# Reworking the quarter-size seven-product GEMMs to wide two-part matmuls: activation layout, PSUM bank plan, product order and the placement of one modulation load per head

A Trainium2 kernel in Tile, reviewed for correctness before it was run.

## The reference

~~~python
import jax
import jax.numpy as jnp
from jax import lax
import numpy as np
D_MODEL = 1024
BATCH = 1
SEQ = 512
DEPTH = 1
SB_HEADS = 16
SB_HEAD_DIM = 64
SB_WIDTH = SB_HEADS * SB_HEAD_DIM
RET_HEADS = 4
RET_QK_DIM = 256
RET_V_DIM = 2 * RET_QK_DIM
RET_QK_WIDTH = RET_HEADS * RET_QK_DIM
RET_V_WIDTH = RET_HEADS * RET_V_DIM
N_BRANCH = 2
BLOCK = 128
D_FF = -(-8 * D_MODEL // (3 * 256)) * 256
ROPE_BASE = 10000.0
EPS = 1e-6
N_MOD = 6
IN_SPLITS = (SB_WIDTH, 2 * SB_WIDTH, 3 * SB_WIDTH,
             3 * SB_WIDTH + RET_QK_WIDTH,
             3 * SB_WIDTH + 2 * RET_QK_WIDTH,
             3 * SB_WIDTH + 2 * RET_QK_WIDTH + RET_V_WIDTH,
             3 * SB_WIDTH + 2 * RET_QK_WIDTH + 2 * RET_V_WIDTH)
IN_WIDTH = 3 * SB_WIDTH + 2 * RET_QK_WIDTH + 2 * RET_V_WIDTH + N_BRANCH * D_MODEL
kernel_name = 'hybrid_stickbreaking_retention_block'
def rmsnorm(t, g):
    tf = t.astype(jnp.float32)
    y = tf * lax.rsqrt(jnp.mean(tf * tf, axis=-1, keepdims=True) + EPS)
    return (y * g.astype(jnp.float32)).astype(t.dtype)
def head_rmsnorm(t):
    tf = t.astype(jnp.float32)
    return (tf * lax.rsqrt(jnp.mean(tf * tf, axis=-1, keepdims=True) + EPS)).astype(t.dtype)
def modulate(h, shift, scale):
    return h * (1.0 + scale[:, None, :]) + shift[:, None, :]
def rotary(t):
    s, d = t.shape[1], t.shape[-1]
    inv_freq = ROPE_BASE ** (-jnp.arange(0, d, 2, dtype=jnp.float32) / d)
    ang = jnp.arange(s, dtype=jnp.float32)[:, None] * inv_freq[None, :]
    cos = jnp.cos(ang)[None, :, None, :]
    sin = jnp.sin(ang)[None, :, None, :]
    t1, t2 = jnp.split(t.astype(jnp.float32), 2, axis=-1)
    return jnp.concatenate([t1 * cos - t2 * sin, t1 * sin + t2 * cos], axis=-1).astype(t.dtype)
def stick_breaking_attention(q, k, v):
    s_len = q.shape[2]
    scale = SB_HEAD_DIM ** -0.5
    outs = []
    for i in range(s_len // BLOCK):
        end = (i + 1) * BLOCK
        qb = q[:, :, i * BLOCK:end]
        kb = k[:, :, :end]
        vb = v[:, :, :end]
        z = jnp.einsum('bhtd,bhsd->bhts', qb, kb).astype(jnp.float32) * scale
        t_pos = i * BLOCK + jnp.arange(BLOCK)
        s_pos = jnp.arange(end)
        mask = s_pos[None, :] < t_pos[:, None]
        log_1m_beta = jnp.where(mask, jax.nn.log_sigmoid(-z), 0.0)
        after = lax.cumsum(log_1m_beta, axis=3, reverse=True) - log_1m_beta
        log_a = jax.nn.log_sigmoid(z) + after
        a = jnp.where(mask, jnp.exp(log_a), 0.0)
        outs.append(jnp.einsum('bhts,bhsd->bhtd', a.astype(v.dtype), vb))
    return jnp.concatenate(outs, axis=2)
def retention(q, k, v):
    out_dtype = v.dtype
    q = q.astype(jnp.float32)
    k = k.astype(jnp.float32)
    v = v.astype(jnp.float32)
    b, h, s_len, dk = q.shape
    dv = v.shape[-1]
    n_chunks = s_len // BLOCK
    log_gamma = jnp.log(1.0 - 2.0 ** (-5.0 - jnp.arange(h, dtype=jnp.float32)))
    idx = jnp.arange(BLOCK, dtype=jnp.float32)
    diff = idx[:, None] - idx[None, :]
    decay_mask = jnp.where(diff >= 0, jnp.exp(jnp.maximum(diff, 0.0) * log_gamma[:, None, None]), 0.0)
    query_decay = jnp.exp((idx + 1.0) * log_gamma[:, None])
    key_decay = jnp.exp((BLOCK - 1.0 - idx) * log_gamma[:, None])
    chunk_decay = jnp.exp(BLOCK * log_gamma)
    qc = q.reshape(b, h, n_chunks, BLOCK, dk)
    kc = k.reshape(b, h, n_chunks, BLOCK, dk)
    vc = v.reshape(b, h, n_chunks, BLOCK, dv)
    scores = jnp.einsum('bhncd,bhnmd->bhncm', qc, kc) * decay_mask[None, :, None]
    intra = jnp.einsum('bhncm,bhnme->bhnce', scores, vc)
    k_dec = kc * key_decay[None, :, None, :, None]
    def step(state, xs):
        q_i, k_i, v_i = xs
        cross = jnp.einsum('bhcd,bhde->bhce', q_i, state) * query_decay[None, :, :, None]
        state = state * chunk_decay[None, :, None, None] + jnp.einsum('bhcd,bhce->bhde', k_i, v_i)
        return state, cross
    xs = (jnp.moveaxis(qc, 2, 0), jnp.moveaxis(k_dec, 2, 0), jnp.moveaxis(vc, 2, 0))
    init = jnp.zeros((b, h, dk, dv), jnp.float32)
    _, cross = lax.scan(step, init, xs)
    out = intra + jnp.moveaxis(cross, 0, 2)
    return out.reshape(b, h, s_len, dv).astype(out_dtype)
def setup_inputs(seed: int = 0) -> dict:
    key = jax.random.key(seed)
    ks = jax.random.split(key, 14)
    def nrm(k, shape, fan_in):
        return jax.random.normal(k, shape, jnp.float32) * (fan_in ** -0.5)
    x = jax.random.normal(ks[0], (BATCH, SEQ, D_MODEL), jnp.float32)
    c = jax.random.normal(ks[1], (BATCH, D_MODEL), jnp.float32)
    w_ada = nrm(ks[2], (DEPTH, D_MODEL, N_MOD * D_MODEL), D_MODEL)
    b_ada = 0.02 * jax.random.normal(ks[3], (DEPTH, N_MOD * D_MODEL), jnp.float32)
    g_norm1 = 1.0 + 0.02 * jax.random.normal(ks[4], (DEPTH, D_MODEL), jnp.float32)
    w_in = nrm(ks[5], (DEPTH, D_MODEL, IN_WIDTH), D_MODEL)
    b_branch = 0.02 * jax.random.normal(ks[6], (DEPTH, N_BRANCH * D_MODEL), jnp.float32)
    w_proj_sb = nrm(ks[7], (DEPTH, SB_WIDTH, D_MODEL), SB_WIDTH)
    w_proj_ret = nrm(ks[8], (DEPTH, RET_V_WIDTH, D_MODEL), RET_V_WIDTH)
    w_out = nrm(ks[9], (DEPTH, D_MODEL, D_MODEL), D_MODEL)
    g_norm2 = 1.0 + 0.02 * jax.random.normal(ks[10], (DEPTH, D_MODEL), jnp.float32)
    w_ffn_in = nrm(ks[11], (DEPTH, D_MODEL, 2 * D_FF), D_MODEL)
    w_ffn_out = nrm(ks[12], (DEPTH, D_FF, D_MODEL), D_FF)
    g_final = 1.0 + 0.02 * jax.random.normal(ks[13], (D_MODEL,), jnp.float32)
    return {'x': x, 'c': c, 'w_ada': w_ada, 'b_ada': b_ada, 'g_norm1': g_norm1,
            'w_in': w_in, 'b_branch': b_branch, 'w_proj_sb': w_proj_sb,
            'w_proj_ret': w_proj_ret, 'w_out': w_out, 'g_norm2': g_norm2,
            'w_ffn_in': w_ffn_in, 'w_ffn_out': w_ffn_out, 'g_final': g_final}
def reference(x, c, w_ada, b_ada, g_norm1, w_in, b_branch, w_proj_sb, w_proj_ret,
              w_out, g_norm2, w_ffn_in, w_ffn_out, g_final):
    b, s_len, _ = x.shape
    c_act = jax.nn.silu(c)
    for l in range(DEPTH):
        mod = jnp.einsum('bd,de->be', c_act, w_ada[l]) + b_ada[l]
        shift1, scale1, gate1, shift2, scale2, gate2 = jnp.split(mod, N_MOD, axis=-1)
        hmix = modulate(rmsnorm(x, g_norm1[l]), shift1, scale1)
        proj = jnp.einsum('bsd,de->bse', hmix, w_in[l])
        sb_q, sb_k, sb_v, r_q, r_k, r_v, r_g, br = jnp.split(proj, IN_SPLITS, axis=-1)
        def sb_heads(t):
            return t.reshape(b, s_len, SB_HEADS, SB_HEAD_DIM).transpose(0, 2, 1, 3)
        o_sb = stick_breaking_attention(sb_heads(sb_q), sb_heads(sb_k), sb_heads(sb_v))
        o_sb = o_sb.transpose(0, 2, 1, 3).reshape(b, s_len, SB_WIDTH)
        rq = rotary(r_q.reshape(b, s_len, RET_HEADS, RET_QK_DIM))
        rk = rotary(r_k.reshape(b, s_len, RET_HEADS, RET_QK_DIM)) * (RET_QK_DIM ** -0.5)
        rv = r_v.reshape(b, s_len, RET_HEADS, RET_V_DIM)
        o_ret = retention(rq.transpose(0, 2, 1, 3), rk.transpose(0, 2, 1, 3), rv.transpose(0, 2, 1, 3))
        o_ret = head_rmsnorm(o_ret.transpose(0, 2, 1, 3)).reshape(b, s_len, RET_V_WIDTH)
        o_ret = jax.nn.silu(r_g) * o_ret
        g_sb, g_ret = jnp.split(jax.nn.sigmoid(br + b_branch[l]), N_BRANCH, axis=-1)
        merged = (g_sb * jnp.einsum('bse,ed->bsd', o_sb, w_proj_sb[l])
                  + g_ret * jnp.einsum('bse,ed->bsd', o_ret, w_proj_ret[l]))
        x = x + gate1[:, None, :] * jnp.einsum('bsd,de->bse', merged, w_out[l])
        hffn = modulate(rmsnorm(x, g_norm2[l]), shift2, scale2)
        a, u = jnp.split(jnp.einsum('bsd,df->bsf', hffn, w_ffn_in[l]), 2, axis=-1)
        x = x + gate2[:, None, :] * jnp.einsum('bsf,fd->bsd', jax.nn.silu(a) * u, w_ffn_out[l])
    return rmsnorm(x, g_final)
_drawn_inputs = setup_inputs
def setup_inputs(seed=0):
    import zlib
    import numpy as np
    out = dict(_drawn_inputs(seed))
    spreads = {}
    factors = {'g_norm1': 4.474, 'b_branch': 8.0, 'g_norm2': 4.448, 'g_final': 2.784}
    for name, (base, spread) in spreads.items():
        noise = np.random.default_rng([zlib.crc32(name.encode()), seed]).standard_normal(out[name].shape)
        drawn = base * np.exp(spread * noise) if base else spread * noise
        out[name] = jnp.asarray(drawn.astype(out[name].dtype))
    for name, factor in factors.items():
        out[name] = (out[name] * factor).astype(out[name].dtype)
    return out
~~~

## The kernel before

This version passed the check below.

Parts that the change does not touch are left out, as marked.

~~~python
from contextlib import ExitStack, nullcontext
import numpy as np
import concourse.bacc as _bacc
import concourse.bass as bass
import concourse.tile as tile
from concourse import mybir
from concourse._compat import with_exitstack
from concourse.bass_utils import run_bass_kernel_spmd
F32 = mybir.dt.float32
F32R = mybir.dt.float32r
I32 = mybir.dt.int32
AF = mybir.ActivationFunctionType
ALU = mybir.AluOpType
PSUM = bass.MemoryType.PSUM
DRAM = bass.MemoryType.DRAM
P = 128
D = 1024
S = 512
KT = D // P
SBH = 16
HD = 64
RH = 4
RK = 256
RV = 512
DFF = 2816
NF = DFF // P
EPS = 1e-6
WCOLS = 1024
C_Q, C_K, C_V = 0, 1024, 2048
C_RQ, C_RK, C_RV, C_RG, C_BR = 3072, 4096, 5120, 7168, 9216
PE_SHIFT = (0,)
FF_CHUNKS = ((0, 1), (1, 2), (3, 2), (5, 2), (7, 2), (9, 2))
def weight_plan():
    plan = []
    def add(key, src, r0, nk, cols):
        plan.append((key, src, r0, nk, cols))
    def rng(a, n):
# ... lines 38 to 73 left out
BUFS = dict(raw=3, araw=2, whi=4, wlo=4, h=8, q=8, v=4, s=8, qp=2, o=8, t=7, ps=4, z=3, av=1, sm=12)
PLAN = weight_plan()
WIDX = {e[0]: n for n, e in enumerate(PLAN)}
ADA = (
# ... lines 78 to 83 left out
GEO = ((0, 0, 0, 512), (1, 0, 128, 384), (2, 0, 256, 256), (2, 256, 384, 128))
SEG = ((0, 1, 384, 896), (1, 2, 0, 0), (2, 1, 0, 512), (3, 0, 0, 0))
TGEO = ((0, 0), (1, 0), (2, 0), (1, 384))
TBANKW = (512, 512, 256)
# ... lines 88 to 97 left out
):
    nc = tc.nc
    cpool = ctx.enter_context(tc.tile_pool(name="cpool", bufs=1))
    wpool = ctx.enter_context(tc.tile_pool(name="wpool", bufs=1))
    apool = ctx.enter_context(tc.tile_pool(name="apool", bufs=1))
    pspool = ctx.enter_context(tc.tile_pool(name="pspool", bufs=8, space=PSUM))
    dpool = ctx.enter_context(tc.tile_pool(name="dpool", bufs=1, space=DRAM))
    uid = [0]
    def nm(s):
        uid[0] += 1
        return f"{s}_{uid[0]}"
    def ps():
        return pspool.tile([P, S], F32, tag="ps", bufs=BUFS["ps"], name=nm("ps"))
    def psa():
        return pspool.tile([P, S], F32, tag="av", bufs=BUFS["av"], name=nm("av"))
    def psz():
        return pspool.tile([P, S], F32, tag="z", bufs=BUFS["z"], name=nm("z"))
    def pair(tag):
        return apool.tile([P, 2, S], F32R, tag=tag, bufs=BUFS[tag], name=nm(tag))
    def tmp():
        return apool.tile([P, S], F32, tag="t", bufs=BUFS["t"], name=nm("t"))
    def otile():
        return apool.tile([P, S], F32, tag="o", bufs=BUFS["o"], name=nm("o"))
    def small(n, dt=F32):
        return cpool.tile([P, n], dt, tag=f"sm{n}{dt}", bufs=BUFS["sm"], name=nm("sm"))
    def f(ap):
        return ap.bitcast(F32)
    NCON = P + 48
    con = cpool.tile([P, NCON], F32, name="con")
    def table(src):
        t = wpool.tile([P, WCOLS], F32, tag="wlo", bufs=BUFS["wlo"], name=nm("table"))
        nc.sync.dma_start(t[:, : src.shape[1]], src)
        return t
    sm = cpool.tile([P, SM_N], F32, name="sm")
    cact = wpool.tile([P, D], F32, tag="whi", bufs=BUFS["whi"], name="cact")
    nc.sync.dma_start(sm, smalls)
    xpairs = [apool.tile([P, 2 * S], F32, tag="q", bufs=BUFS["q"], name=nm("x")) for _ in range(KT // 2)]
# ... lines 135 to 141 left out
    ones = cpool.tile([P, P], F32, name="ones")
    nc.vector.memset(ones, 1.0)
    eps = cpool.tile([P, 1], F32, name="eps")
    nc.vector.memset(eps, EPS)
    eps8 = cpool.tile([P, 1], F32, name="eps8")
    nc.vector.memset(eps8, D // P * EPS)
    shifts = cpool.tile([P, KT], F32, name="shifts")
# ... lines 149 to 151 left out
    mod = cpool.tile([P, 48], F32, name="mod")
    ccol, g1b = mod[:, 0:KT], mod[:, KT : 2 * KT]
    negones = cpool.tile([P, P], F32R, name="negones")
    nc.vector.tensor_scalar_mul(negones, ones, -1.0)
    def load_raw(src, n, tag="raw"):
        raw = wpool.tile([P, WCOLS], F32, tag=tag, bufs=BUFS[tag], name=nm(tag))
        nc.sync.dma_start(raw[:, :n], src[:, :n])
        return raw
    def split(dst_hi, dst_lo, src, scale=1.0, eng=None):
        nc.scalar.activation(dst_hi, src, AF.Copy, scale=scale)
        if isinstance(scale, float) and scale == 1.0:
# ... lines 163 to 168 left out
    def weight(key, adding=False):
# ... lines 170 to 174 left out
        hi = wpool.tile([P, WCOLS], F32R, tag="whi", bufs=BUFS["whi"], name=nm("whi"))
        lo = wpool.tile([P, WCOLS], F32R, tag="wlo", bufs=BUFS["wlo"], name=nm("wlo"))
# ... lines 177 to 182 left out
        return v(hi), v(lo)
    def mm(o, lhs, rhs, start, stop):
        return nc.tensor.matmul(o, lhs, rhs, start=start, stop=stop, skip_group_check=True).ins
    def mm3(o, lh, ll, rh, rl, start, stop):
        mm(o, lh, rh, start, False)
        mm(o, lh, rl, False, False)
        return mm(o, ll, rh, False, stop)
    def gemm(o, w, acts, start=True, stop=True, t0=0, t1=S, ks=None):
        hi, lo = w
        n = len(acts)
# ... lines 193 to 199 left out
    def ada_raw(n, tag):
        raws = []
        for half in range(2):
            raw = (apool if tag == "s" else wpool).tile([P, D], F32, tag=tag, bufs=BUFS[tag], name=nm(tag))
# ... lines 204 to 219 left out
    def sumsq(x, acc, eng=None):
# ... lines 221 to 225 left out
        return acc
    def colsum(o, sq, first=True, last=True):
        for b in range(4):
            mm(o[:, b : b + 1], sq[:, b * P : (b + 1) * P], ones[:, 0:1],
# ... lines 230 to 256 left out
    HALVES = (slice(0, 256), slice(256, 512))
# ... lines 258 to 271 left out
    PI = range(2)
    last_diag = [None]
    def bcast(yc, o=None):
        y, cst = yc
        o = o or psz()
        for b in range(4):
            dg = cpool.tile([P, P], F32, tag="diag", bufs=3, name=nm("diag"))
# ... lines 279 to 294 left out
    def ada_load(n):
        res = {}
        for half in (1, 0) if n == 0 else (0, 1):
            raw = apool.tile([P, D], F32, tag="s", bufs=BUFS["s"], name=nm("sraw"))
# ... lines 299 to 301 left out
    def start_weight(kt):
        raw = load_raw(wp[WIDX[("start", kt)]], WCOLS)
        hi = wpool.tile([P, WCOLS], F32R, tag="whi", bufs=BUFS["whi"], name=nm("whi"))
        lo = wpool.tile([P, WCOLS], F32R, tag="wlo", bufs=BUFS["wlo"], name=nm("wlo"))
# ... lines 306 to 341 left out
    ALL = slice(0, S)
# ... lines 343 to 355 left out
    with tc.manual_schedule(engines={nc.vector.engine, nc.scalar.engine, nc.tensor.engine}):
# ... lines 357 to 415 left out
        QK, GATES = range(4), range(4, 8)
# ... lines 417 to 574 left out
    def ret_scores(h, qk):
# ... lines 576 to 578 left out
        for j in (3, 2, 1, 0):
            bank, c, t0, w = GEO[j]
            js = slice(j * P, (j + 1) * P)
            for n, (q, k) in enumerate(((q1, k1), (q2, k2))):
                mm3(z[bank][:, c : c + w], k[:, 0, js], k[:, 1, js], q[:, 0, t0:S], q[:, 1, t0:S],
                    n == 0 and j != 2, n == 1)
        for j in (3, 2, 1, 0):
            bank, c, t0, w = GEO[j]
            if bank not in st:
                st[bank] = pair("s")
            hl = st[bank]
            split(hl[:, 0, c : c + w], hl[:, 1, c : c + w], z[bank][:, c : c + w],
                  gk[:, h * 4 + j : h * 4 + j + 1])
        for bank, c, _, _ in reversed(GEO):
# ... lines 593 to 601 left out
    def ret_out(h, st, vt):
        banks = [psz(), psz(), psz(), psa()]
        ssq = small(4)
        for b, o in enumerate(banks):
            for j in range(b + 1):
                bank, c, t0, _ = GEO[j]
                at = c + b * P - t0
                x, y = (st[bank][:, i, at : at + P] for i in range(2))
                mm(o, x, vt[j][:, 0, :], j == 0, False)
                mm(o, x, vt[j][:, 1, :], False, False)
                mm(o, y, vt[j][:, 0, :], False, j == b)
            nc.scalar.activation(tmp(), o, AF.Square, accum_out=ssq[:, b : b + 1])
        return banks, ret_scale(h, ssq)
    def ret_gate(h, banks, y, sgs, between=lambda: None):
        for b, (o, sg) in enumerate(zip(banks, sgs)):
            nc.vector.scalar_tensor_tensor(sg, o, y[:, b : b + 1], sg, op0=ALU.mult, op1=ALU.mult)
        ys = []
        for e, o in enumerate((psz(), psz(), psz(), psa())):
            for b, sg in enumerate(sgs):
                nc.tensor.transpose(o[:, b * P : (b + 1) * P], sg[:, e * P : (e + 1) * P], ident)
            hl = pair("s")
            last_ys[0] = split(hl[:, 0, :], hl[:, 1, :], o).ins
            ys.append(hl)
            between()
        return ys
    spill = dpool.tile([8, P, S], F32, name="spill")
    gspill = dpool.tile([8, P, S], F32, name="gspill")
    qkspill = dpool.tile([2, P, 2 * S], F32, name="qkspill")
    vspill = dpool.tile([8, P, 2, S], F32, name="vspill")
    def ret_proj(h, ys, before=lambda i: None):
        for i in range(4):
            before(i)
            with tc.issue_after(last_ys[0]) if h == 3 and i > 1 else nullcontext():
                hi, lo = weight(("pr", h, i))
            for c in range(2):
                o = ps()
                gemm(o, (hi[:, :, c * P : (c + 1) * P], lo[:, :, c * P : (c + 1) * P]), ys)
                t = otile()
                nc.scalar.activation(t, o, AF.Copy)
                if h == 0:
                    nc.sync.dma_start(spill[2 * i + c], t)
                else:
                    nc.gpsimd.dma_start(spill[2 * i + c], t, accum_op=ALU.add)
    def gate(i):
        o = ps()
        gemm(o, weight(("br", i)), hs)
        two = wpool.tile([P, WCOLS], F32, tag="araw", bufs=BUFS["araw"], name=nm("g"))
        g = two[:, :S]
        nc.scalar.activation(g, o, AF.Sigmoid, bias=sm[:, SM_BB + i : SM_BB + i + 1])
        return g, two[:, S:]
    def ret_mix(d):
        g, r = gate(8 + d)
        nc.gpsimd.dma_start(r, spill[d])
        late_mixes.append((d, g, r))
    late_mixes = []
    def ret_mixed():
        while late_mixes:
            d, g, r = late_mixes.pop()
            nc.vector.tensor_mul(g, g, r)
            nc.gpsimd.dma_start(spill[d], g)
    gains2 = []
    later = list(range(8, 24))
    def ada_early(tag="araw"):
        n = later.pop(0)
        return n, ada_raw(n, tag)
    def ada_kept(n, sh, sc):
        if 12 <= n < 20:
            j = n - 12
            gains2.append((gain(sc, sm[:, SM_G2 + j : SM_G2 + j + 1]), sh))
    def ada_after(ins, loaded=None):
        with tc.issue_after(ins.ins):
            n, raws = loaded or ada_early()
            ada_kept(n, *ada(n, raws))
    halved = []
    def ada_half(ins):
        with tc.issue_after(ins.ins):
            if not halved:
                n, raws = ada_early()
                halved.append((n, raws, ada_column(raws[0], ADA[n][0])))
            else:
                n, raws, col = halved.pop()
                ada_kept(n, col, ada_column(raws[1], ADA[n][1]))
    def quarter(tag):
        return pair(tag).rearrange("p a b -> p (a b)")
    def tiles(t):
        return t.rearrange("p (k c) -> p k c", k=4)
    def raw_quarter(tag):
        return apool.tile([P, 2 * S], F32, tag=tag, bufs=BUFS[tag], name=nm(tag))
    def wtile(tag):
        if tag in ("s", "h", "q", "v"):
            return quarter(tag)
        return wpool.tile([P, WCOLS], F32R, tag=tag, bufs=BUFS[tag], name=nm(tag))
    def low_dma(src, hi, lo):
        nc.scalar.activation(lo, f(hi), AF.Copy, scale=-1.0)
        nc.gpsimd.dma_start(lo, src.bitcast(F32R), accum_op=ALU.add)
        return hi, lo
    def split_dma(src, hi, lo):
        return low_dma(src, high(src, hi), lo)
    def high(t, hi):
        nc.scalar.activation(hi, t, AF.Copy)
        return hi
    def low(t, hi, lo):
        last_low[0] = nc.vector.tensor_sub(lo, t, f(hi))
        return hi, lo
    def sv_acts():
        def part_of(lo, kh, th):
            return [hs[4 * kh + k][:, lo, th * 256 : th * 256 + 256] for k in range(4)]
        acts = {}
        for key, kh, th in (("A11", 0, 0), ("A12", 1, 0), ("A22", 1, 1)):
            acts[key] = part_of(0, kh, th), part_of(1, kh, th)
        def part_h(kh, th):
            return [(ts[4 * kh + k][:, th * 256 : th * 256 + 256], shift(4 * kh + k)) for k in range(4)]
        def shift(n):
            return shifts[:, n : n + 1]
        def parts(t, tag):
            n = 2 if tag == "o" else 4
            his, los = [], []
            for k in range(0, 4, n):
                hi, lo = (
                    apool.tile([P, n * 256], F32R, tag=tag, bufs=BUFS[tag], name=nm(tag)) for _ in range(2)
                )
                src = t[:, k * 256 : (k + n) * 256]
                nc.scalar.activation(hi, src, AF.Copy)
                nc.vector.tensor_sub(lo, src, f(hi))
                his += [hi[:, i * 256 : i * 256 + 256] for i in range(n)]
                los += [lo[:, i * 256 : i * 256 + 256] for i in range(n)]
            return his, los
        def s_sum(dst, x, sc, y, op0, op1):
            for k in range(4):
                d = slice(k * 256, k * 256 + 256)
                u, v = (t[:, d] if hasattr(t, "shape") else t[k][0] for t in (x, y))
                nc.vector.scalar_tensor_tensor(dst[:, d], u, sc[k], v, op0=op0, op1=op1)
        a11, a12, a21, a22 = part_h(0, 0), part_h(1, 0), part_h(0, 1), part_h(1, 1)
        low_k = [shift(k) for k in range(4)]
        high_k = [shift(4 + k) for k in range(4)]
        yield acts
        t, s3 = raw_quarter("s"), raw_quarter("s")
        both = cpool.tile([P, 4], F32, name="both")
        nc.vector.tensor_add(both, shifts[:, 0:4], shifts[:, 4:8])
        s_sum(t, a21, [both[:, k : k + 1] for k in range(4)], a22, ALU.add, ALU.add)
        yield
        acts["S1"] = parts(t, "q")
        s_sum(t, t, low_k, a11, ALU.subtract, ALU.subtract)
        yield
        acts["S2"] = parts(t, "q")
        yield
        for k in range(4):
            nc.vector.tensor_sub(s3[:, k * 256 : k * 256 + 256], a11[k][0], a21[k][0])
        yield
        acts["S3"] = parts(s3, "qp")
        s_sum(t, a12, high_k, t, ALU.add, ALU.subtract)
        yield
        acts["S4"] = parts(t, "o")
        yield
    def sv_raw(name, half, c, piece, tag):
        if tag == "s":
            r = raw_quarter(tag)
        else:
            r = wpool.tile([P, WCOLS], F32, tag=tag, bufs=BUFS[tag], name=nm(tag))
        nc.sync.dma_start(r, wp[WIDX[name, half, c, piece]])
        return r
    def sv_parts(raw, dma=False, tags=("whi", "wlo")):
        hi, lo = wtile(tags[0]), wtile(tags[1])
        return split_dma(raw, hi, lo) if dma else low(raw, high(raw, hi), lo)
    BANKS, HALF = (lambda t: t[2]), (lambda t: (t[0], t[2]))
    def sv_product(key, pieces, banks=None, order=None, first=False, only=lambda n, b: True):
        ah, al = sacts[key]
        first = first or banks is None
        banks = banks or [ps(), ps()]
        steps = [(n, k, b) for n in PI for k in PI for b in PI if only(n, b)]
        for n, k, b in sorted(steps, key=order or (lambda t: 0)):
            hi, lo = pieces[n]
            o = banks[b]
            wh, wl = (t[:, k * 512 : k * 512 + 512] for t in (hi, lo))
            c = slice(b * P, b * P + P)
            x, y = ah[2 * n + k][:, c], al[2 * n + k][:, c]
            mm(o, x, wh, first and n == 0 and k == 0, False)
            mm(o, x, wl, False, False)
            last_mm[0] = mm(o, y, wh, False, n == 1 and k == 1)
        return banks
    vts = {}
    def sv_store(n, hc, srcs):
        for g in range(2):
            vt = vts[2 * hc + g, n] = pair("v" if hc == 0 else "s")
            for b in range(2):
                t4 = vt[:, b, :].rearrange("p (r s d) -> p r s d", r=2, s=4)
                src = srcs[b][:, g * 256 : g * 256 + 256].rearrange("p (r s d) -> p r s d", r=2, s=2)
                split(t4[:, :, 0:4:3, :], t4[:, :, 1:3, :], src)
            if hc:
                nc.gpsimd.dma_start(vspill[2 * g + n], f(vt))
    rvts, rsgs = {}, {}
    def rv_store(n, hc, srcs):
        for b in range(2):
            if hc:
                sg = srcs[b]
                nc.scalar.activation(sg, sg, AF.Silu)
                rsgs[2 * n + b] = sg
            else:
                vt = rvts[2 * n + b] = pair("v")
                split(vt[:, 0, :], vt[:, 1, :], srcs[b])
    def sub(a, b, out):
        for x, y, o in zip(a, b, out):
            nc.vector.tensor_sub(o, x, y)
    def copied(z, us):
        for t, o in zip(us, z):
            nc.scalar.activation(t, o, AF.Copy)
        return us
    def seven_last(name, h, gate, store, early):
        b11 = [sv_raw(name, 0, 0, n, "s") for n in PI]
        b12 = [sv_raw(name, 0, 1, n, "araw") for n in PI]
        w1 = [sv_parts(r) for r in b11]
        x = [ps(), ps()]
        late = lambda n, b: n == b == 1
        sv_product("A11", w1, x, BANKS, first=True, only=lambda n, b: not late(n, b))
        ys = gate()
        sv_product("A11", w1, x, first=True, only=late)
        b22 = []
        ret_proj(h, ys, lambda i: b22.extend(sv_raw(name, 1, 1, n, "s") for n in PI) if i == 2 else None)
        b21 = [sv_raw(name, 1, 0, n, "raw") for n in PI]
        with tc.issue_after(last_ys[0]):
            sub(b12, b11, b11)
        sub(b22, b12, b12)
        sub(b22, b11, b22)
        z = copied(x, [ps(), ps()])
        w5 = [sv_parts(t) for t in b11]
        loaded = [ada_early("s") for _ in range(early)]
        def dots():
            if loaded:
                ada_after(last_low[0], loaded.pop(0))
        w6 = [sv_parts(t) for t in b22]
        v = sv_product("S1", w5, [psz(), psz()], first=True)
        w2 = [sv_parts(r) for r in b21]
        sub(b21, b22, b21)
# ... lines 835 to 839 left out
        dots()
        b22 = [sv_raw(name, 1, 1, n, "s") for n in PI]
        store(0, 0, sv_product("A12", w2, x))
        w3 = [sv_parts(r) for r in b22]
        for t, o in zip(c22, sv_product("S3", w7, z)):
            nc.vector.tensor_add(t, t, o)
        w4 = [sv_parts(t) for t in b21]
        next(soon)
        store(1, 1, c22)
        for t, o in zip(u2, sv_product("S4", w3, v)):
            nc.vector.tensor_add(t, t, o)
        store(0, 1, u2)
        store(1, 0, sv_product("A22", w4, z))
        dots()
    def seven(name, h, gate, store, scores=lambda: None, outs=lambda: None, early=3,
              turn=lambda: None, fill=None):
        w1, w2, b11, b12, b21, b22 = ([] for _ in range(6))
        def ahead(i):
            if i:
                turn()
            if i == 0 and not b11:
                b11.extend(sv_raw(name, 0, 0, n, "s") for n in PI)
                b12.extend(sv_raw(name, 0, 1, n, "araw") for n in PI)
            elif i == 1 and not w1:
                for n, r in enumerate(b11):
                    if fill:
                        w1.append(low_dma(wp[WIDX[name, 0, 0, n]], high(r, wtile("v")), wtile("v")))
                    else:
                        w1.append(sv_parts(r, False, "vv"))
            elif i == 2:
                b22.extend(sv_raw(name, 1, 1, n, "s") for n in PI)
            elif i == 3:
                sub(b12, b11, b11)
        if gate:
            ys = gate()
            ret_proj(h, ys, ahead)
            b21.extend(sv_raw(name, 1, 0, n, "raw") for n in PI)
        else:
            ahead(0)
            ahead(1)
            def differences():
                b21.extend(sv_raw(name, 1, 0, n, "raw") for n in PI)
                ahead(3)
                w2.extend(sv_parts(r, False) for r in b21)
# ... lines 884 to 890 left out
        turn()
        x = sv_product("A11", w1, order=BANKS)
        z = copied(x, [ps() for _ in PI])
        w2 = w2 or [sv_parts(r) for r in b21]
        loaded = [ada_early("s") for _ in range(early)]
        w6 = [sv_parts(t) for t in b22]
        sub(b21, b22, b21)
# ... lines 898 to 900 left out
        store(0, 0, a12)
        w5 = [sv_parts(t) for t in b11]
        def dots():
            if loaded:
                ada_after(last_low[0], loaded.pop(0))
        dots()
        sv_product("S2", w6, z)
        u2 = copied(z, [tmp() for _ in PI])
        w7 = [sv_parts(t) for t in b12]
        dots()
        v = sv_product("S1", w5)
        b22 = [sv_raw(name, 1, 1, n, "s") for n in PI]
        w4 = [sv_parts(t) for t in b21]
        if fill:
            fill("last")
        dots()
        sv_product("S3", w7, z)
        c22 = copied(z, [tmp() for _ in PI])
        with tc.issue_after(last_mm[0]):
            scores()
        for t, o in zip(c22, v):
            nc.vector.tensor_add(t, t, o)
        store(1, 1, c22)
        w3 = [sv_parts(t) for t in b22]
        store(1, 0, sv_product("A22", w4, z))
        outs()
        for t, o in zip(u2, sv_product("S4", w3, v)):
            nc.vector.tensor_add(t, t, o)
        store(0, 1, u2)
    def quarter_product(key, w, o, first=False):
        hi, lo = (tiles(t) for t in w)
        ah, al = sacts[key]
        for i in PI:
            c, oc = slice(i * P, i * P + P), o[:, i * 256 : i * 256 + 256]
            for k in range(4):
                ins = mm3(oc, hi[:, k, c], lo[:, k, c], ah[k], al[k],
                          first and i == 0 and k == 0, i == 1 and k == 3)
        return ins
    def quarters(key, between, late, biases=(None, None), begun=False):
        def load(half, c, tag):
            r = wpool.tile([P, WCOLS], F32, tag=tag, bufs=BUFS[tag], name=nm(tag))
            nc.sync.dma_start(r, wp[WIDX[(*key, half, c)]])
            return r
        def turned(t):
            return t.rearrange("p (f h c) -> p h f c", f=2, h=2)
        def as_two(o):
            return o.rearrange("p (f c) -> p f c", f=2)
        def take(out, o, bias):
            if bias is None:
                return nc.scalar.activation(out, as_two(o), AF.Copy)
            for f_ in PI:
                nc.scalar.activation(out[:, f_], as_two(o)[:, f_], AF.Identity, bias=bias[f_])
        b11, b12 = (load(0, c, "araw") for c in PI)
        b21, b22 = (load(1, c, "raw") for c in PI)
        w1 = sv_parts(b11)
        if begun:
            yield
        nc.vector.tensor_sub(b11, b12, b11)
        w5 = sv_parts(b11)
        nc.vector.tensor_sub(b11, b22, b11)
        x, z, v = ps(), ps(), ps()
        quarter_product("A11", w1, x, True)
        nc.scalar.activation(z, x, AF.Copy)
        quarter_product("S1", w5, v, True)
        w6 = sv_parts(b11)
        nc.vector.tensor_sub(b12, b22, b12)
        w3 = sv_parts(b22)
        if not late:
            between()
        p5 = tmp()
        nc.scalar.activation(p5, v, AF.Copy)
        quarter_product("S2", w6, z)
        w7 = sv_parts(b12)
        out1, out2 = raw_quarter("s"), raw_quarter("s")
        t1, t2 = turned(out1), turned(out2)
        take(t2[:, 0], z, biases[1])
        ins = quarter_product("S4", w3, v)
        nc.vector.tensor_add(t2[:, 0], t2[:, 0], as_two(v))
        if late:
            with tc.issue_after(ins), tc.issue_after(last_low[0].ins):
                between()
        w2 = sv_parts(b21)
        nc.vector.tensor_sub(b21, b21, b11)
        quarter_product("S3", w7, z)
        take(t2[:, 1], z, biases[1])
        nc.vector.tensor_add(t2[:, 1], t2[:, 1], as_two(p5))
        w4 = sv_parts(b21)
        quarter_product("A12", w2, x)
        take(t1[:, 0], x, biases[0])
        yield out2
        quarter_product("A22", w4, z)
        take(t1[:, 1], z, biases[0])
        yield out1
    def ret_qk(h, between):
        k, q = quarters(("qk", h), between, True)
        res = {}
        def turn(n):
            t = (q, k)[n // 2]
            res[n] = rotary_half(t[:, 0:S], t[:, S:], n % 2)
        return res, [lambda n=n: turn(n) for n in (2, 3, 0, 1)]
    def gate_bias(i):
        return sm[:, SM_BB + i : SM_BB + i + 1]
    def gate_store(d, t):
        nc.sync.dma_start(gspill[d : d + 2].rearrange("k p c -> p k c"), t.rearrange("p (k c) -> p k c", k=2))
    def gate_out(d, banks):
        t = raw_quarter("s")
        for n, o in enumerate(banks):
            nc.scalar.activation(t[:, n * S : n * S + S], o, AF.Identity, bias=gate_bias(d + n))
        gate_store(d, t)
    def qk_out(p, banks):
        t = raw_quarter("s")
        for n, o in enumerate(banks):
            nc.scalar.activation(t[:, n * S : n * S + S], o, AF.Copy, scale=(0.125, 1.0)[n])
        nc.sync.dma_start(qkspill[p], t)
    def qk_load(p):
        kt_ = pair("q")
        for hf in PI:
            qt = pair("q")
            rows = qkspill[p, hf * HD : hf * HD + HD]
# ... lines 1020 to 1024 left out
    def qk_split(p):
        for h in (2 * p, 2 * p + 1):
            qt, k = sbq[h], sbk[h]
            split(qt[:, 0, :], qt[:, 1, :], f(qt[:, 1, :]))
            hi = apool.tile([P, S], F32R, tag="t", bufs=BUFS["t"], name=nm("t"))
            nc.scalar.activation(hi, f(k), AF.Copy)
            nc.vector.tensor_sub(k[HD:P], f(k[HD:P]), f(hi[HD:P]))
            nc.scalar.activation(k[0:HD], f(k[0:HD]), AF.Copy)
    def gate_pair(d, ws):
        banks = [ps(), ps()]
        for o, w in zip(banks, ws):
            gemm(o, w, hs)
        gate_out(d, banks)
    ws, rest = ([weight(("br", i)) for i in two] for two in ((4, 5), (6, 7)))
    for d in PI:
        qk_out(d, g_ps[2 * d : 2 * d + 2])
    qk = rotary(*qk_ps[:2]) + rotary(*qk_ps[2:])
    steps = sv_acts()
    sacts = next(steps)
    def some(n):
        for _ in range(n):
            next(steps)
    def fill(differences):
        if differences is None:
            return some(2)
        if differences == "last":
            return some(1)
        gate_pair(4, ws)
        some(3)
        differences()
        gate_pair(6, rest)
    st, outs = {}, []
    seven(("vg", 0), 0, None, rv_store, lambda: st.update(ret_scores(0, qk)), lambda: outs.extend(ret_out(0, st, [rvts[b] for b in range(4)])),
          early=1, fill=fill)
    sgs = [rsgs[b] for b in range(4)]
    for h in range(3):
        ys = []
        qk, turns = ret_qk(h + 1, lambda: ys.extend(ret_gate(h, *outs, sgs)))
        st, outs = {}, []
        def turn():
            if turns:
                turns.pop(0)()
        vt = lambda: [rvts[b] for b in range(4)]
        ada_after(last_low[0])
        seven(("vg", h + 1), h, lambda: ys, rv_store, lambda: st.update(ret_scores(h + 1, [qk[n] for n in range(4)])),
              lambda: outs.extend(ret_out(h + 1, st, vt())), early=3 if h else 3, turn=turn)
        sgs = [rsgs[b] for b in range(4)]
    table_load = []
    def last_gate():
        ys = ret_gate(3, *outs, sgs)
        table_load.append(sigmoid_tables())
        return ys
    qk_load(0)
    soon = quarters(("bg",), lambda: (qk_split(0), qk_load(1)), False,
                    [[gate_bias(2 * c + n) for n in PI] for c in PI], True)
    seven_last("sv", 3, last_gate, sv_store, 2)
    act_table = table_load[0]
    diag = table(consts[:, NCON + 2 * S :])
    stick_sets = sticks()
    def sb_v(g):
        sbv[g] = [pair("v") for _ in PI]
        for n, vt in enumerate(sbv[g]):
            nc.sync.dma_start(f(vt), vspill[2 * (g - 2) + n])
    sbv.update({g: [vts[g, n] for n in PI] for g in PI})
    mixes = [(ret_mix, d) for d in range(8)]
    def mix(n):
        for _ in range(n):
            fn, d = mixes.pop(0)
            fn(d)
    gate_store(2, next(soon))
# ... lines 1095 to 1098 left out
    def heads(h):
        with tc.issue_after(act_table.ins):
            ins = act_table
            if h:
                if h % 8 == 1 and h > 8:
                    sb_v(2)
                    sb_v(3)
                avs, ins = sb_turn(*fronts.pop(h - 1))
            if h < 16:
                fronts[h] = sb_front(h)
                with nullcontext() if h else tc.issue_after(last_low[0].ins):
                    sb_scan(*fronts[h])
            with tc.issue_after(ins.ins):
                sb_sums()
                ret_mixed()
            if h:
                if h % 2:
                    o_sb[h // 2] = otile()
                due.append(lambda: sb_out(h - 1, avs))
    for h in range(17):
        heads(h)
# ... lines 1120 to 1128 left out
        else:
            qp = sb_q(p)
            mix(h in (0,))
    acts = []
    for j in range(8):
        hl = pair("q" if j < 4 else "s")
        split(hl[:, 0, :], hl[:, 1, :], o_sb[j])
        acts.append(hl)
    ms = []
    for d in range(8):
        o = ps()
        gemm(o, weight(("ps", d)), acts)
        r, t = tmp(), tmp()
        nc.gpsimd.dma_start(r, spill[d])
# ... lines 1143 to 1145 left out
        nc.vector.tensor_add(t, t, r)
        hl = pair("h")
        ins = split(hl[:, 0, :], hl[:, 1, :], t)
        ms.append(hl)
        if later:
            ada_after(ins)
    def half_colsum(sq, half):
        o = psz()
        for b in range(2):
            c = half.start + b * P
            mm(o[:, b : b + 1], sq[:, c : c + P], ones[:, 0:1], b == 0, b == 1)
        return o
    def half_scale(o, then=lambda: None):
# ... lines 1159 to 1163 left out
        for b in range(2):
            dg = cpool.tile([P, P], F32, tag="diag", bufs=3, name=nm("diag"))
            nc.vector.tensor_scalar(dg, ident, y[:, b : b + 1], cst, op0=ALU.mult, op1=ALU.mult)
            dgs.append(dg)
        return dgs
    def half_bcast(dgs):
        r = psz()
        for b in range(2):
            mm(r[:, b * P : (b + 1) * P], ones, dgs[b], b == 0, b == 1)
        return r[:, 0:256]
    def half_rms(sq, half):
        return half_bcast(half_scale(half_colsum(sq, half)))
    x1 = [None] * 8
    def residual(d, o, gcol, hv=slice(0, S)):
        return nc.vector.scalar_tensor_tensor(
            x1[d][:, hv], o[:, hv], mod[:, gcol + d : gcol + d + 1], x1[d][:, hv],
# ... lines 1180 to 1185 left out
    def parted(t):
        return t.rearrange("p (k h c) -> p k h c", k=2, h=2)
    def high7(key, src, tags):
        acts7[key] = two = [quarter(t) for t in tags]
        for n, t in enumerate(two):
            ins = nc.scalar.activation(
                parted(t)[:, :, 0, :], src[:, n * S : n * S + S].rearrange("p (k c) -> p k c", k=2), AF.Copy
            )
        return ins.ins
    def low7(key, src, halves=(0, 1)):
        for n in halves:
            t = parted(acts7[key][n])
# ... lines 1198 to 1200 left out
        return ins.ins
    def act7(key, k):
        t = acts7[key][k // 2]
        c = k % 2 * S
        return t[:, c : c + 256], t[:, c + 256 : c + S], t[:, c : c + S]
    WIDE, LOWD = 2, (2,)
    ready = {}
    raws_of, sums_of = {}, {}
    def load_ff(p, half, c, tag):
# ... lines 1210 to 1213 left out
        r = wpool.tile([P, WCOLS], F32, tag=tag, bufs=BUFS[tag], name=nm(tag))
        nc.sync.dma_start(r, wp[WIDX["ff", p, half, c]])
        return r
    SUM = {5: ((0, 1), (0, 0)), 6: ((1, 1), 5), 4: ((1, 0), 6), 7: ((1, 1), (0, 1))}
# ... lines 1218 to 1262 left out
    SEVEN = {1: "A11", 2: "A12", 3: "S4", 4: "A22", 5: "S1", 6: "S2", 7: "S3"}
    part = {}
    def product(p, n, o, first, last, at=None, then=None, late=None):
        hi, lo = (tiles(t) for t in ready.pop((p, n)))
        ah, al, _ = zip(*(act7(SEVEN[n], k) for k in range(4)))
# ... lines 1268 to 1281 left out
        if late:
# ... lines 1283 to 1288 left out
            return ins
    def wide_product(p, n, banks, first, last):
        hi, lo = (tiles(t) for t in ready.pop((p, n)))
        for i, o in enumerate(banks):
# ... lines 1293 to 1403 left out
    NP, NC, AHEAD = NF // 2, len(FF_CHUNKS), 4
    chunk_of = {p: c for c, (p0, n) in enumerate(FF_CHUNKS) for p in range(p0, p0 + n)}
    ff_acts = {c: [] for c in range(NC)}
    FIRST = [(0, 1), (0, 2), (1, 1), (0, 4), (1, 2), (0, 6), (0, 5), (0, 7)]
# ... lines 1408 to 1454 left out
    with tc.manual_schedule(engines={nc.vector.engine, nc.scalar.engine, nc.tensor.engine}):
# ... lines 1456 to 1461 left out
        def add_square(sq, hv):
            nc.vector.tensor_add(acc[:, hv], acc[:, hv], sq)
        def scaled(m, kh, ks, hv, r):
            for k in ks:
                a, sh = gains2[4 * kh + k]
# ... lines 1467 to 1608 left out
    FULL, LAST = range(3), range(3, 8)
# ... lines 1610 to 1617 left out
    with tc.manual_schedule(engines={nc.vector.engine, nc.scalar.engine, nc.tensor.engine}):
# ... lines 1619 to 1626 left out
        gfh = cpool.tile([P, P], F32, tag="diag", bufs=3, name=nm("gfh"))[:, 0:8]
# ... lines 1628 to 1634 left out
        fin = {
            (hv.start, half): wpool.tile([P, WCOLS], F32, tag=tag, bufs=BUFS[tag], name=nm("fin"))
# ... lines 1637 to 1642 left out
        def norm(d):
            two = fin[0, d // 4][:, d % 4 * 256 : (d % 4 + 2) * 256].rearrange("p (k t) -> p k t", k=2)
            nc.vector.tensor_mul(two, two, r[:, h0].unsqueeze(1).to_broadcast([P, 2, 256]))
            nc.sync.dma_start(columns[d * P : (d + 2) * P, :].rearrange("(k p) t -> p k t", k=2), two)
        def row_sums(o, sq, first=False, last=False):
            for b in range(2):
                mm(o[:, b : b + 1], sq[:, b * P : (b + 1) * P], ones[:, 0:1], first and b == 0, last and b == 1)
# ... lines 1650 to 1769 left out
def kernel(**inputs):
# ... lines 1771 to 1773 left out
    aps = [nc.dram_tensor(n, a.shape, mybir.dt.from_np(a.dtype), kind="ExternalInput").ap()
           for n, a in ins.items()]
    o = nc.dram_tensor("out_0_dram", (D, S), F32, kind="ExternalOutput").ap()
# ... lines 1777 to 1784 left out
~~~

## The change

The activation parts are stored with high and low halves side by side, so one 512-column matmul multiplies a high weight block by both at once, and only the low-weight term needs a second, 256-column matmul. `quarters` now keeps its P1 chain in two wide banks per output pair, saves one P1 bank in `out1`, and folds the two bank halves together in `take`. The products that must stay separate use the narrow form. The modulation dot that stood before each head's `seven` is loaded at the end of the previous `seven` and run early in `quarters`.

~~~diff
--- before.py
+++ after.py
@@ -703,30 +703,28 @@
     def low(t, hi, lo):
         last_low[0] = nc.vector.tensor_sub(lo, t, f(hi))
         return hi, lo
     def sv_acts():
-        def part_of(lo, kh, th):
-            return [hs[4 * kh + k][:, lo, th * 256 : th * 256 + 256] for k in range(4)]
+        def as_acts(both):
+            return [t[:, 0, :] for t in both], [t[:, 1, :] for t in both], both
         acts = {}
         for key, kh, th in (("A11", 0, 0), ("A12", 1, 0), ("A22", 1, 1)):
-            acts[key] = part_of(0, kh, th), part_of(1, kh, th)
+            acts[key] = as_acts([hs[4 * kh + k][:, :, th * 256 : th * 256 + 256] for k in range(4)])
         def part_h(kh, th):
             return [(ts[4 * kh + k][:, th * 256 : th * 256 + 256], shift(4 * kh + k)) for k in range(4)]
         def shift(n):
             return shifts[:, n : n + 1]
         def parts(t, tag):
-            n = 2 if tag == "o" else 4
-            his, los = [], []
+            n = 1 if tag == "o" else 2
+            both = []
             for k in range(0, 4, n):
-                hi, lo = (
-                    apool.tile([P, n * 256], F32R, tag=tag, bufs=BUFS[tag], name=nm(tag)) for _ in range(2)
-                )
-                src = t[:, k * 256 : (k + n) * 256]
-                nc.scalar.activation(hi, src, AF.Copy)
-                nc.vector.tensor_sub(lo, src, f(hi))
-                his += [hi[:, i * 256 : i * 256 + 256] for i in range(n)]
-                los += [lo[:, i * 256 : i * 256 + 256] for i in range(n)]
-            return his, los
+                hl = apool.tile([P, n * S], F32R, tag=tag, bufs=BUFS[tag], name=nm(tag))
+                hl = hl.rearrange("p (k h c) -> p k h c", k=n, h=2)
+                src = t[:, k * 256 : (k + n) * 256].rearrange("p (k c) -> p k c", k=n)
+                nc.scalar.activation(hl[:, :, 0, :], src, AF.Copy)
+                nc.vector.tensor_sub(hl[:, :, 1, :], src, f(hl[:, :, 0, :]))
+                both += [hl[:, i] for i in range(n)]
+            return as_acts(both)
         def s_sum(dst, x, sc, y, op0, op1):
             for k in range(4):
                 d = slice(k * 256, k * 256 + 256)
                 u, v = (t[:, d] if hasattr(t, "shape") else t[k][0] for t in (x, y))
@@ -764,9 +762,9 @@
         hi, lo = wtile(tags[0]), wtile(tags[1])
         return split_dma(raw, hi, lo) if dma else low(raw, high(raw, hi), lo)
     BANKS, HALF = (lambda t: t[2]), (lambda t: (t[0], t[2]))
     def sv_product(key, pieces, banks=None, order=None, first=False, only=lambda n, b: True):
-        ah, al = sacts[key]
+        ah, al, _ = sacts[key]
         first = first or banks is None
         banks = banks or [ps(), ps()]
         steps = [(n, k, b) for n in PI for k in PI for b in PI if only(n, b)]
         for n, k, b in sorted(steps, key=order or (lambda t: 0)):
@@ -788,9 +786,9 @@
                 src = srcs[b][:, g * 256 : g * 256 + 256].rearrange("p (r s d) -> p r s d", r=2, s=2)
                 split(t4[:, :, 0:4:3, :], t4[:, :, 1:3, :], src)
             if hc:
                 nc.gpsimd.dma_start(vspill[2 * g + n], f(vt))
-    rvts, rsgs = {}, {}
+    rvts, rsgs, kept_ada = {}, {}, []
     def rv_store(n, hc, srcs):
         for b in range(2):
             if hc:
                 sg = srcs[b]
@@ -913,8 +911,10 @@
         w4 = [sv_parts(t) for t in b21]
         if fill:
             fill("last")
         dots()
+        if name[1] < 3:
+            kept_ada.append(ada_early("s"))
         sv_product("S3", w7, z)
         c22 = copied(z, [tmp() for _ in PI])
         with tc.issue_after(last_mm[0]):
             scores()
@@ -926,11 +926,23 @@
         outs()
         for t, o in zip(u2, sv_product("S4", w3, v)):
             nc.vector.tensor_add(t, t, o)
         store(0, 1, u2)
-    def quarter_product(key, w, o, first=False):
+    def as_two(o):
+        return o.rearrange("p (f c) -> p f c", f=2)
+    def quarter_product(key, w, banks, first=False):
         hi, lo = (tiles(t) for t in w)
-        ah, al = sacts[key]
+        ah, _, both = sacts[key]
+        for i, o in enumerate(banks):
+            c = slice(i * P, i * P + P)
+            for k in range(4):
+                mm(as_two(o), hi[:, k, c], both[k], first and k == 0, False)
+            for k in range(4):
+                ins = mm(o[:, 256:S], lo[:, k, c], ah[k], False, k == 3)
+        return ins
+    def narrow_product(key, w, o, first=False):
+        hi, lo = (tiles(t) for t in w)
+        ah, al, _ = sacts[key]
         for i in PI:
             c, oc = slice(i * P, i * P + P), o[:, i * 256 : i * 256 + 256]
             for k in range(4):
                 ins = mm3(oc, hi[:, k, c], lo[:, k, c], ah[k], al[k],
@@ -942,27 +954,35 @@
             nc.sync.dma_start(r, wp[WIDX[(*key, half, c)]])
             return r
         def turned(t):
             return t.rearrange("p (f h c) -> p h f c", f=2, h=2)
-        def as_two(o):
-            return o.rearrange("p (f c) -> p f c", f=2)
-        def take(out, o, bias):
-            if bias is None:
-                return nc.scalar.activation(out, as_two(o), AF.Copy)
-            for f_ in PI:
-                nc.scalar.activation(out[:, f_], as_two(o)[:, f_], AF.Identity, bias=bias[f_])
+        def take(out, banks, bias=None):
+            for n, o in enumerate(banks):
+                if bias is None:
+                    nc.scalar.activation(out[:, n], o[:, 0:256], AF.Copy)
+                else:
+                    nc.scalar.activation(out[:, n], o[:, 0:256], AF.Identity, bias=bias[n])
+                nc.vector.tensor_add(out[:, n], out[:, n], o[:, 256:S])
+        def parts_added(half, c, r):
+            hi = high(r, wtile("whi"))
+            return low_dma(wp[WIDX[(*key, half, c)]], hi, wtile("wlo"))
         b11, b12 = (load(0, c, "araw") for c in PI)
         b21, b22 = (load(1, c, "raw") for c in PI)
         w1 = sv_parts(b11)
         if begun:
             yield
         nc.vector.tensor_sub(b11, b12, b11)
         w5 = sv_parts(b11)
         nc.vector.tensor_sub(b11, b22, b11)
-        x, z, v = ps(), ps(), ps()
-        quarter_product("A11", w1, x, True)
-        nc.scalar.activation(z, x, AF.Copy)
-        quarter_product("S1", w5, v, True)
+        if kept_ada:
+            ada_after(last_low[0], kept_ada.pop())
+        z, x = [ps(), ps()], [ps(), ps()]
+        v = x[0]
+        quarter_product("A11", w1, z, True)
+        out1 = raw_quarter("s")
+        nc.scalar.activation(out1[:, 0:S], z[0], AF.Copy)
+        nc.scalar.activation(x[1], z[1], AF.Copy)
+        narrow_product("S1", w5, v, True)
         w6 = sv_parts(b11)
         nc.vector.tensor_sub(b12, b22, b12)
         w3 = sv_parts(b22)
         if not late:
@@ -970,12 +990,12 @@
         p5 = tmp()
         nc.scalar.activation(p5, v, AF.Copy)
         quarter_product("S2", w6, z)
         w7 = sv_parts(b12)
-        out1, out2 = raw_quarter("s"), raw_quarter("s")
+        out2 = raw_quarter("s")
         t1, t2 = turned(out1), turned(out2)
         take(t2[:, 0], z, biases[1])
-        ins = quarter_product("S4", w3, v)
+        ins = narrow_product("S4", w3, v)
         nc.vector.tensor_add(t2[:, 0], t2[:, 0], as_two(v))
         if late:
             with tc.issue_after(ins), tc.issue_after(last_low[0].ins):
                 between()
@@ -984,13 +1004,14 @@
         quarter_product("S3", w7, z)
         take(t2[:, 1], z, biases[1])
         nc.vector.tensor_add(t2[:, 1], t2[:, 1], as_two(p5))
         w4 = sv_parts(b21)
+        nc.scalar.activation(x[0], out1[:, 0:S], AF.Copy)
+        quarter_product("A22", w4, z)
+        take(t1[:, 1], z, biases[0])
+        yield out2
         quarter_product("A12", w2, x)
         take(t1[:, 0], x, biases[0])
-        yield out2
-        quarter_product("A22", w4, z)
-        take(t1[:, 1], z, biases[0])
         yield out1
     def ret_qk(h, between):
         k, q = quarters(("qk", h), between, True)
         res = {}
@@ -1064,9 +1085,8 @@
         def turn():
             if turns:
                 turns.pop(0)()
         vt = lambda: [rvts[b] for b in range(4)]
-        ada_after(last_low[0])
         seven(("vg", h + 1), h, lambda: ys, rv_store, lambda: st.update(ret_scores(h + 1, [qk[n] for n in range(4)])),
               lambda: outs.extend(ret_out(h + 1, st, vt())), early=3 if h else 3, turn=turn)
         sgs = [rsgs[b] for b in range(4)]
     table_load = []
~~~

## The check

The check is the build for the chip, then a run in the instruction-level simulator with its race detector on. The run must end, and the outputs must be finite and agree with the reference within bounds. The ways it can end:

A. it passes
B. a data race: two accesses to the same memory (SBUF, PSUM or DRAM) that nothing orders, a PSUM bank conflict among them
C. a semaphore race: a wait that different increments can meet, or an increment or clear that is not ordered with a wait and can change what the wait sees
D. deadlock or hang: instructions wait on each other for ever, whether the build finds the cycle, the simulator stops, or the run times out
E. NaN or inf turns up in an output or on the way
F. wrong values: finite, but they differ from the reference by more than the check allows
G. a read of memory that was never written or still holds another tile's data, or an access out of bounds
H. the build refuses the kernel: no space, an operand or instruction that the hardware rules do not allow, or a check of the builder such as low-precision accumulation
I. the chip stops the program with an error

## The review, before the run

**PSUM slots (highest risk).** `z, x = [ps(), ps()], [ps(), ps()]` takes all four banks of tag `ps`, where the old code took three.
- At entry, every earlier `ps` tile has its last access earlier in the code. In `seven`, `v` ends at the `u2` add and `z` at `store(1, 0, ...)`; `seven_last` is alike.
- Inside `quarters`, `between()` is `ret_gate` (`psz`/`psa` only) or `qk_split`/`qk_load` (no visible PSUM use).
- For `("bg",)`, `x` stays held across `yield out2`. `z` is finished by then, so two banks are free, and a `gate` in `mix` needs one. The unseen lines between the two `next(soon)` calls deserve the least trust.

**The moved dot.** `ada_after(last_low[0], kept_ada.pop())` now runs while `outs` still holds three `psz` banks and `psa`. A PSUM need there in their tags would have to wait for them to be released. The raws are `[P, D]` blocks, two per entry, and `cact` is `[P, D]`. That points to free-axis dots without PSUM.

**Written bits.** `x[1]` is seeded by `activation(x[1], z[1], AF.Copy)` and later accumulated with start False.
- This is the dependence that the old `activation(z, x, AF.Copy)` had. The visible previous users of `ps` banks write all 512 columns, so the bits are set.
- `x[0]` had its bits set by `narrow_product("S1", w5, v, True)`: the first matmul clears the bank, and the second block overwrites and sets its own columns.
- The high columns in `quarter_product` never get a stop flag, but old `mm3` also stopped only on the second block, and `skip_group_check=True` is set.

**Lifetime of `v = x[0]`.** P5 is copied to `p5`, S4 accumulates, vector adds `as_two(v)` into `t2[:, 0]`, and only then does `activation(x[0], out1[:, 0:S])` restore P1. Tile tracks these dependencies. `take(t1[:, 1], ...)` overwrites columns 256:512 and 768:1024 of `out1` only after that restore. All 1024 columns are finally written.

**Algebra.** `z` holds P1, then +S2, +S3, +A22; `x` holds P1 + A12. Each bank carries hi·hi in 0:256 and hi·lo + lo·hi in 256:512, and `take` adds the two. Weights, signs, biases and yield order (`out2`, `out1`) are unchanged.

**Bank conflicts.** In `take`, vector reads `o[:, 256:S]` only after scalar wrote `out[:, n]`, so the two engines never read one bank together. Scalar on `z[1]` beside vector on `z[0]` uses different banks.

**Tag `s` (8 slots).** At the kept load, all `loaded` raws have been consumed by `dots()`. Second `b22` 2 + kept 2 + `st` 3 = 7. The kept pair is released before `out1` is written. Then `out1`, `out2`, four `ys` and two `b11` make 8, as before.

**Tags `whi`/`wlo`.** First writes run w1, w5, w6, w3, w7, w2, w4. Even with one slot pinned, w4 waits only for S4, which precedes it on PE.

**Modulation counts.** Sevens 0, 1 and 2 each append one entry, and qk quarters 1, 2 and 3 each pop one. `name[1] < 3` excludes the last, so `("bg",)` finds the list empty. The total is 1+1+3+1+3+1+3 = 13, as before, with `n` and `gains2` in the same order.

**Shapes.** `parts` makes the same tile counts and sizes: two 1024-wide for `q`/`qp`, four 512-wide for `o`. `both[k]` is `[P, 2, 256]` against `as_two(o)`, also `[P, 2, 256]`: 512 fp32 columns, the one-bank limit that the Trainium skill's PSUM page gives. Both visible users of `sacts` unpack three values. `parts_added` is never called.

**Numerics.** The terms are the same, and the P1 copies stay in fp32.

A 87%, B 2%, C 1%, D 4%, E 1%, F 2%, G 1%, H 2%, I 0%.

Forecast: A.

## The result

The version passed the check. It also gave the right result on a Trainium2 chip.

## Which parts matter

Each of these was run through the same check:

- the change without its part at lines 717 to 768 (from `n = 2 if tag == "o" else 4`) of the kernel before: was refused by the build ("ValueError: too many values to unpack (expected 2) /   line 1800, in kernel: kernel_body(tc, *aps, o) /   line 1080, in kernel_body: seven(("vg", 0), 0, None, rv_store, lambda: st.update(ret_scores(0, qk)), lambda: outs.extend(ret_out(0, st, [rvts[b] for b in range(4)])),")

## Why

The change holds because the new bank plan keeps P1 (the A11 product) alive in places that nothing else touches until it is needed. The activation layout, the fold and the load counts also agree with it.

**The split sum.** `quarter_product` multiplies a high weight block by `both[k]`, which is `[P, 2, 256]`. This puts high·high in columns 0:256 and high·low in 256:512. `mm(o[:, 256:S], lo[:, k, c], ah[k], False, k == 3)` adds low·high to the second half. `take` copies the first half and adds the second. These are the three terms of `mm3`. The only start flag, `first and k == 0`, sits on a 512-column matmul. A start on the low-weight matmul would overwrite the high·low sum in 256:512 and clear the written bits of 0:256, where a later product would then overwrite instead of add.

**Seeded banks.** `nc.scalar.activation(x[1], z[1], AF.Copy)` is followed by A12 without a start flag. The Trainium skill's PSUM page says that scalar writes leave the written bits alone, so earlier matmuls must have set them. The visible users of tag `ps` write whole banks. For `x[0]`, `narrow_product("S1", w5, v, True)` sets both 256-column blocks. Its start is limited to `i == 0`. A start on block 1 as well would clear block 0's bits, and S4 would then lose P5 there.

**Sharing `x[0]`.** `v = x[0]` carries P5, then P5 + S4. The add of `as_two(v)` into `t2[:, 0]` stands before `nc.scalar.activation(x[0], out1[:, 0:S], AF.Copy)`, and Tile orders the two. With the restore above that add, the sum would take P1 instead.

**Sharing `out1`.** `t1[:, 1]` covers columns 256:512 and 768:1024, so it overlaps the saved `out1[:, 0:S]`. The restore precedes `take(t1[:, 1], z, biases[0])` on the same engine, with a tracked dependency. If that `take` came first, columns 256:512 of the saved bank, the high·low and low·high terms of P1's first output block, would be gone and the output wrong. The overlap arises only because `out1` serves as both save area and output.

**PSUM slots.** `z` and `x` fill all four `ps` banks. The earlier users in `seven` end at `store(1, 0, ...)` and at the `u2` adds, which precede `quarters` in code. The retention outputs sit in tags `z` and `av`.

**Modulation loads.** Sevens 0, 1 and 2 append one entry each, and qk quarters 1, 2 and 3 pop one each. All `loaded` entries are consumed before the append, so the order of `later` and `gains2` is kept. The dot now runs while `outs` holds three `z` banks and `av`. The body of `ada` is left out, so the full pass is what shows that it needs no bank that it cannot get.

**The run with a part left out.** It restores the old `parts` and the old two-value unpack in `sv_product`, while A11, A12 and A22 come as three values. The build stops with "too many values to unpack (expected 2)" under the first `seven`. The last frame is not printed, but `ah, al = sacts[key]` on "A11" fits. This shows that the layout part must move together with the other parts. It says nothing about the bank plan, the product order or the moved dot.

**Not settled.** None of the slips above was tried (not run). The slot margins in tags `s`, `whi` and `wlo` rest on counting and on the one passing build. Whether the change saves time is not shown.

## On a chip

The run on a Trainium2 chip also gave the right result, so little is left open for these inputs. By the Trainium skill's PSUM page, the chip raises no error when written bits are wrong, so the seeded banks still depend on earlier matmuls in this kernel having set every column. Speed on the chip is not shown.

## The review in hindsight

The forecast was right. The step that decided it was following each bank of `z` and `x` through P1, P5, S4 and the restore. In particular: "`take(t1[:, 1], ...)` overwrites columns 256:512 and 768:1024 of `out1` only after that restore". That is one of the two reuses that the new plan creates, beside `v = x[0]`, and the review closed it with column numbers.

The written-bits paragraph was also needed, since both `x` banks are seeded by scalar copies and accumulated without a start.

Two steps leaned on inference. That the modulation dot uses no PSUM was read off the shapes of its raws. Some lines near `next(soon)` could not be seen, and the review named them as the least trusted place. The pass agrees with both inferences.

"Both visible users of `sacts` unpack three values" is a small slip in the count. There are three such places: `sv_product`, `quarter_product` and `narrow_product`. All three do unpack three values. The run with a part left out shows that this check guards against a real failure.

## What to carry to other kernels

When a PSUM bank is seeded by a scalar copy and then accumulated without a start flag, check that earlier matmuls set the written bits on every column of every quadrant in use, and that no later start in that bank clears them. When a buffer is both a save area and an output, work out the exact columns of each write and confirm that the restore comes first. When a helper's return gains a member, find every place that unpacks it: the run with the layout part left out was refused at build for that reason.
